# A change to a kernel

A Trainium2 kernel in Tile. Each change is traced through the code before it is run; then its result is given, and at the end why.

## The inputs

From the reference program:

~~~python
D_MODEL = 1024
BATCH = 1
SEQ = 1024
DEPTH = 1
DSA_PATTERNS = ((128, 1), (512, 4), (2048, 16))
DSA_GROUPS = 3
DSA_HEADS = 8
DSA_HEAD_DIM = 64
DSA_WIDTH = DSA_HEADS * DSA_HEAD_DIM
DSA_BLOCK = 128
ROPE_THETA = 10000.0
GDN_HEADS = 8
GDN_KEY_DIM = 64
GDN_VAL_DIM = 64
GDN_K_WIDTH = GDN_HEADS * GDN_KEY_DIM
GDN_V_WIDTH = GDN_HEADS * GDN_VAL_DIM
GDN_CONV = 4
GDN_CHUNK = 64
NORM_EPS = 1e-6
IN_SIZES = (
    DSA_GROUPS * 3 * DSA_WIDTH,
    DSA_WIDTH,
    2 * GDN_K_WIDTH + GDN_V_WIDTH,
    GDN_V_WIDTH,
    GDN_HEADS,
    GDN_HEADS,
    D_MODEL,
    D_MODEL,
)
IN_WIDTH = sum(IN_SIZES)
kernel_name = 'hybrid_dilated_attn_gated_deltanet_block'
_drawn_inputs = setup_inputs
def setup_inputs(seed: int = 0) -> dict:
    key = jax.random.key(seed)
    ks = jax.random.split(key, 12)
    f32 = jnp.float32
    x = jax.random.normal(ks[0], (BATCH, SEQ, D_MODEL), f32)
    norm_w = 1.0 + 0.05 * jax.random.normal(ks[1], (DEPTH, D_MODEL), f32)
    w_in = jax.random.normal(ks[2], (DEPTH, D_MODEL, IN_WIDTH), f32) * D_MODEL ** -0.5
    conv_w = jax.random.normal(ks[3], (DEPTH, GDN_CONV, 2 * GDN_K_WIDTH + GDN_V_WIDTH), f32) * GDN_CONV ** -0.5
    a_log = jnp.log(jax.random.uniform(ks[4], (DEPTH, GDN_HEADS), f32, 1.0, 16.0))
    dt_bias = 0.5 * jax.random.normal(ks[5], (DEPTH, GDN_HEADS), f32)
    gdn_norm_w = 1.0 + 0.05 * jax.random.normal(ks[6], (DEPTH, GDN_VAL_DIM), f32)
    w_up_a = jax.random.normal(ks[7], (DEPTH, DSA_WIDTH, D_MODEL), f32) * DSA_WIDTH ** -0.5
    w_up_b = jax.random.normal(ks[8], (DEPTH, GDN_V_WIDTH, D_MODEL), f32) * GDN_V_WIDTH ** -0.5
    w_out = jax.random.normal(ks[9], (DEPTH, D_MODEL, D_MODEL), f32) * D_MODEL ** -0.5
    final_norm_w = 1.0 + 0.05 * jax.random.normal(ks[10], (D_MODEL,), f32)
    return {'x': x, 'norm_w': norm_w, 'w_in': w_in, 'conv_w': conv_w, 'a_log': a_log,
            'dt_bias': dt_bias, 'gdn_norm_w': gdn_norm_w, 'w_up_a': w_up_a, 'w_up_b': w_up_b,
            'w_out': w_out, 'final_norm_w': final_norm_w}
def setup_inputs(seed=0):
    import zlib
    import numpy as np
    out = dict(_drawn_inputs(seed))
    spreads = {}
    factors = {'gdn_norm_w': 3.654}
    for name, (base, spread) in spreads.items():
        noise = np.random.default_rng([zlib.crc32(name.encode()), seed]).standard_normal(out[name].shape)
        drawn = base * np.exp(spread * noise) if base else spread * noise
        out[name] = jnp.asarray(drawn.astype(out[name].dtype))
    for name, factor in factors.items():
        out[name] = (out[name] * factor).astype(out[name].dtype)
    return out
~~~

## The kernel

This version passes the check below. Parts that the changes do not touch are left out, as marked.

~~~python
from contextlib import ExitStack
import numpy as np
import concourse.bass as bass
import concourse.tile as tile
from concourse import mybir
from concourse._compat import with_exitstack
F32 = mybir.dt.float32
F16 = mybir.dt.float16
BF16 = mybir.dt.bfloat16
AF = mybir.ActivationFunctionType
ALU = mybir.AluOpType
AX = mybir.AxisListType
PSUM = bass.MemoryType.PSUM
S = 1024
D = 1024
KT = 8
EPS = 1e-6
H_SCALE = 16.0
W_SCALE = 256.0
P_SCALE = 1.0 / (H_SCALE * W_SCALE)
NEG = -1.0e30
U_ATT = 0
U_GDN = 18
# ... lines 24 to 29 stand in the diff
ATT_PACE = (2, 2, 1)
ATT_PACE_LAST = (2, 1, 1)
V_LAG = 14
K_LAG = 4
# ... lines 34 to 39 stand in the diff
    return U_ATT + (g * 2 + hs) * 3 + what
def gdn_unit(hb, what):
    return U_GDN + hb * 3 + what
@with_exitstack
def hybrid_block(ctx: ExitStack, tc: tile.TileContext, A):
    nc = tc.nc
    V, SC, PE, GP = nc.vector, nc.scalar, nc.tensor, nc.gpsimd
    def STT(out, in0, scalar, in1, op0, op1, eng=None):
        (eng or V).scalar_tensor_tensor(out, in0, scalar, in1, op0=op0, op1=op1)
    def TT(out, in0, in1, op, eng=None):
        (eng or V).tensor_tensor(out, in0, in1, op)
    ctx.enter_context(tc.manual_schedule(engines={nc.tensor.engine}))
    base = ctx.enter_context(tc.tile_pool(name="base", bufs=1))
    ps = ctx.enter_context(tc.tile_pool(name="ps", bufs=1, space=PSUM))
    def bank(tag, bufs):
        return ps.tile([128, 512], F32, name=f"ps_{tag}", tag=tag, bufs=bufs)
    start = [ctx.enter_context(ExitStack()) for _ in range(2)]
    wst = ctx.enter_context(tc.tile_pool(name="wst", bufs=1))
# ... lines 58 to 96 left out
    h_hi = base.tile([128, KT, S], F16, name="h_hi", tag="h_hi")
    h_lo = base.tile([128, KT, S], F16, name="h_lo", tag="h_lo")
    nw16 = base.tile([128, KT], F32, name="nw16")
    V.tensor_scalar(nw16, normw, H_SCALE, None, op0=ALU.mult)
    first = base.tile([128, 1], F32, name="first")
    SC.activation(first, epsc, AF.Sqrt)
    def load_w(src, c, n=256, eng=None):
        st = wst.tile([128, 4, n], F32, name="wstage", tag="wstage", bufs=2)
        (eng or nc.gpsimd).dma_start(out=st, in_=src[:, 4 * c:4 * c + 4])
        return st
    def w_hi(st, hi, c):
# ... lines 108 to 115 stand in the diff
        ks = list(ks)
        for i, k in enumerate(ks):
            PE.matmul(out, lhsT=wh(k), rhs=mh(k), start=first and i == 0, stop=False, skip_group_check=True)
            PE.matmul(out, lhsT=wh(k), rhs=ml(k), start=False, stop=False, skip_group_check=True)
            PE.matmul(out, lhsT=wl(k), rhs=mh(k), start=False, stop=last and i == len(ks) - 1,
                      skip_group_check=True)
            yield
    def mm3(*a, **kw):
        for _ in mm3_steps(*a, **kw):
            pass
    def proj(w, ct, hf, out):
        hi, lo = w
        p = bank("mm", 3)
        cs, ts = slice(ct * 128, ct * 128 + 128), slice(hf * 512, hf * 512 + 512)
        n = 0
        for _ in mm3_steps(p, (lambda k: hi[:, k, cs], lambda k: lo[:, k, cs]),
                           (lambda k: h_hi[:, k, ts], lambda k: h_lo[:, k, ts])):
            n += 1
            if n == KT:
                out(p)
            yield
# ... lines 137 to 143 stand in the diff
            self.late.append((self.now + n, fn))
        def split(self, st, hi, lo, c):
            w_hi(st, hi, c)
            w_lo(st, hi, lo, c)
        def fetch(self, src, tiles, at):
            for c in range(2):
                with tc.high_priority():
                    st = load_w(src, c)
                if at:
# ... lines 153 to 176 stand in the diff
            for fn in due:
                fn()
            return True
        def tick(self, n, limit=None):
            for _ in range(n):
                if limit in self.done or not self.step():
                    break
        def until(self, name):
            while name not in self.done:
                assert self.step()
# ... lines 187 to 192 stand in the diff
    def add_squares(i, acc, c):
        eng = GP
        for k in (4 * c, 4 * c + 2):
            dst = acc if k == 0 else sp.tile([128, 2, 256], F32, name="sq", tag="sq", bufs=2)
            SC.activation(dst, xs[i][:, k:k + 2], AF.Square)
            if k:
                TT(acc, acc, dst, ALU.add, eng)
        if c:
            TT(acc[:, 0], acc[:, 0], acc[:, 1], ALU.add, eng)
# ... lines 202 to 220 left out
    def split_h(i, c, n=4):
        for k in range(4 * c, 4 * c + 4, n):
            x, hl = xs[i][:, k:k + n], [h[:, k:k + n, i * 256:i * 256 + 256] for h in (h_hi, h_lo)]
            SC.copy(hl[0], x)
            TT(hl[1], x, hl[0], ALU.subtract)
    def quarter(p, w, ct, i):
        cs, ts = slice(ct * 128, ct * 128 + 128), slice(i * 256, i * 256 + 256)
# ... lines 228 to 234 left out
        SC.activation(s0, s0, AF.Identity, bias=epsc, scale=1.0 / D)
        SC.activation(s1, s1, AF.Sqrt, bias=s0, scale=1.0 / D)
# ... lines 237 to 246 left out
    def split_rows(t, pts, cs=(0, 1)):
        for c in cs:
            p = pts[c].rearrange("p (k n) -> p k n", k=4)
            hi, lo = [h[:, 4 * c:4 * c + 4, t * 128:t * 128 + 128] for h in (h_hi, h_lo)]
            SC.activation(hi, p, AF.Copy, scale=H_SCALE)
            STT(lo, p, H_SCALE, hi, ALU.mult, ALU.subtract)
    def rows_product(ps_, w, t, c):
        ts = slice(t * 128, t * 128 + 128)
# ... lines 255 to 260 left out
    src = [A["w"][att_unit(2, 0, i)] for i in range(2)]
# ... lines 262 to 274 left out
    with tc.manual_schedule(engines={nc.vector.engine, nc.scalar.engine}):
        wq, wk = w_first
# ... lines 277 to 337 left out
        for ct in range(2):
# ... lines 339 to 341 left out
    o2 = ctx.enter_context(tc.tile_pool(name="o2", bufs=1))
    oT = {}
    def new_oT(br, ct, pool):
        n = 2 if ct < 2 else 3
        oT[br, ct] = pool.tile([128, S], F32, name=f"oT{br}{ct}", tag=f"oT{br}{n}", bufs=n)
# ... lines 347 to 351 left out
    kp = kp_.enter_context(tc.tile_pool(name="keys", bufs=1, side="right"))
    kT = [kp.tile([128, 16, 64], F32, name=f"kT{c}") for c in range(4)]
# ... lines 354 to 362 left out
    def rope_evict(p, ct, offset=None):
        with tc.high_priority(offset=offset):
# ... lines 365 to 367 left out
    def rope_half(g, pt, hf, ab, offset=0):
        d = DIL[g]
        ts = slice(hf * 512, hf * 512 + 512)
        with tc.high_priority(offset=offset):
# ... lines 372 to 394 left out
        def gen(w):
            pt = rope_tiles()
            pieces = pieces_of(tiles(), what)
            for hf in range(2):
                ab = []
                def out(p):
                    ab.append(rope_evict(p, len(ab)))
                    if len(ab) == 2:
                        rope_half(g, pt, hf, ab)
                        if hf == 1:
                            rope_out(pt, pieces)
                for ct in range(2):
                    yield from proj(w, ct, hf, out)
# ... lines 408 to 446 left out
        def gen(w):
            wh, wl = w
            Vh = ap.tile([128, 8, 256], F16, name="Vh", tag="Vh", bufs=2)
            Vl = ap.tile([128, 8, 256], F16, name="Vl", tag="Vl", bufs=2)
            tiles().extend([Vh, Vl])
            for jj in range(4):
                p = bank("mm", 3)
                for u in range(2):
                    j = 2 * jj + u
                    for i, _ in enumerate(mm3_steps(
                            p[:, u * 256:u * 256 + 256], (lambda k: tok(g, h_hi, k, j), lambda k: tok(g, h_lo, k, j)),
                            (lambda k: wh[:, k], lambda k: wl[:, k]), first=(u == 0))):
                        if u == 1 and i == KT - 1:
                            with tc.high_priority():
                                vh = Vh[:, 2 * jj:2 * jj + 2].rearrange("p a b -> p (a b)")
                                vl = Vl[:, 2 * jj:2 * jj + 2].rearrange("p a b -> p (a b)")
                                SC.activation(vh, p, AF.Copy, scale=H_SCALE * P_SCALE)
                                STT(vl, p, H_SCALE * P_SCALE, vh, ALU.mult, ALU.subtract)
                        if i % 2:
                            yield
        return gen
    cexp = 0.125 / (H_SCALE * H_SCALE)
    def att_run(g, hs, ts, pace):
        Q, K, Kl, Vh, Vl = ts
        steps = [(j, par) for j in range(8) for par in range(2)]
# ... lines 472 to 483 left out
                osbs[j] = ap.tile([128, 264], F32, name="osb", tag="osb", bufs=3)
# ... lines 485 to 506 left out
        def turn(s):
# ... lines 508 to 515 left out
            th = ap.tile([128, 512], F16, name="th", tag="th", bufs=2)
            tl = ap.tile([128, 512], F16, name="tl", tag="tl", bufs=2)
# ... lines 518 to 521 left out
        def values(s):
# ... lines 523 to 525 left out
            th, tl = ths.pop(s)
            if par == 0:
                pos[j] = bank("O", 1)
            po = pos[j]
# ... lines 530 to 543 left out
            osb = osbs.pop(j)
# ... lines 545 to 567 left out
    def combine(hs, j, osb):
        rows = slice(j * 128, j * 128 + 128)
# ... lines 570 to 581 left out
        SC.activation(f, sml, AF.Exp, scale=-1.0)
# ... lines 583 to 589 left out
        for i, src in ((1, og[:, 0, :256]), (2, og[:, 1, :256]), (0, osb[:, :256])):
# ... lines 591 to 594 left out
        def turn_out():
            pt = bank("G", 2)
            for c in range(2):
                PE.transpose(pt[:, c * 128:c * 128 + 128], acc[:, c * 128:c * 128 + 128], ident)
            for c in range(2):
                SC.copy(oT["a", 2 * hs + c][:, rows], pt[:, c * 128:c * 128 + 128])
        return turn_out
    wba = wst.tile([128, 4, 256], F32, name="wba", tag="wstage", bufs=2)[:, 0, :128].rearrange("p (k c) -> p k c", c=16)
    nc.gpsimd.dma_start(out=wba, in_=A["w_ba"])
    wbas = base.tile([128, KT, 32], F16, name="wbas", tag="diag", bufs=1)
    SC.activation(wbas[:, :, 0:16], wba, AF.Copy, scale=W_SCALE)
    STT(wbas[:, :, 16:32], wba, W_SCALE, wbas[:, :, 0:16], ALU.mult, ALU.subtract)
# ... lines 607 to 614 stand in the diff
                    def take(p):
# ... lines 616 to 634 stand in the diff
        def get():
            if s not in tiles:
                tiles[s] = list(qk_tiles())
            return tiles[s]
        return get
    for s in sets:
        src = [A["w"][att_unit(*s, i)] for i in range(3)]
        if s != sets[0]:
            feed.add(("q",) + s, src[0], rope_unit(s[0], tiles_of(s), 0))
            feed.add(("k",) + s, src[1], rope_unit(s[0], tiles_of(s), 1))
        feed.add(("v",) + s, src[2], v_unit(s[0], tiles_of(s)))
        if s == (0, 0):
# ... lines 647 to 652 stand in the diff
                new_oT("a", 2 * s[1] + c, o2)
        feed.tick(ATT_LEAD if s != sets[0] else 24)
        pace = {sets[0]: (2, 1, 1), sets[-2]: (3, 2, 2)}.get(s, ATT_PACE)
        feed.run(att_run(*s, tiles[s], pace), limit=("v",) + nxt)
    feed.until(("v",) + sets[-1])
    ropex.close()
    o3 = ctx.enter_context(tc.tile_pool(name="o3", bufs=1))
    for c in range(2):
        new_oT("a", 2 + c, o3)
    pctx = ctx.enter_context(ExitStack())
    pp_ = pctx.enter_context(tc.tile_pool(name="gpre", bufs=1))
    gpool[:] = pp_, "gst"
    def conv_unit(hb, what, dst_of, then=None):
        def gen(w):
            for c in range(2):
# ... lines 668 to 670 left out
                for hf in range(2):
                    def take(p):
                        with tc.high_priority():
                            xc = pp_.tile([128, 515], F32, name="xc", tag="xc", bufs=2)
                            if hf == 0:
                                V.memset(xc[:, 0:3], 0.0)
                            else:
                                V.tensor_copy(xc[:, 0:3], last[0][:, 512:515])
                            SC.copy(xc[:, 3:515], p)
                            a = pp_.tile([128, 512], F32, name="ca", tag="ca", bufs=2)
                            SC.activation(a, p, AF.Copy, scale=cw[:, cidx, 3:4])
                            for j in (2, 1, 0):
                                STT(a, xc[:, j:j + 512], cw[:, cidx, j:j + 1], a, ALU.mult, ALU.add)
                            th = pp_.tile([128, 512], F32, name="cth", tag="cth", bufs=1)
                            SC.activation(th, a, AF.Tanh)
                            if hb == 0:
                                STT(dst[:, 8 * hf:8 * hf + 8].rearrange("p c i -> p (c i)"), th, 1.0, a,
                                    ALU.add, ALU.mult)
                            else:
                                dv = dst[:, 8 * hf:8 * hf + 8].rearrange("p (t c) i -> p t c i", c=2)
                                tv, av = [x.rearrange("p (t c i) -> p t c i", c=2, i=64) for x in (th, a)]
                                for b in range(2):
                                    STT(dv[:, :, b], tv[:, :, 1 - b], 1.0, av[:, :, 1 - b], ALU.add, ALU.mult)
                        last.append(xc)
                        if hf == 1 and then:
                            then(c, dst)
# ... lines 697 to 699 left out
        for hb in hbs:
# ... lines 701 to 705 left out
    for hb in range(2):
        conv_unit(hb, 1, lambda c, hb=hb: kT[2 * hb + c])
# ... lines 708 to 728 left out
    SC.activation(tmpa, tmpa, AF.Exp, scale=-1.0)
    SC.activation(tmpa, tmpa, AF.Ln, bias=onec)
# ... lines 731 to 741 left out
    for c2 in range(2):
# ... lines 743 to 753 left out
    SC.copy(hi4, pg[:, 192:256].rearrange("p (a t h) -> p a t h", a=2, t=8))
    ggf = gg.rearrange("p t h -> p (t h)")
    PE.matmul(pg[:, 0:64], lhsT=upto, rhs=ggf, start=False, stop=True, skip_group_check=True)
    PE.matmul(pg[:, 64:128], lhsT=later, rhs=ggf, start=False, stop=True, skip_group_check=True)
    SC.activation(eG.rearrange("p t h -> p (t h)"), pg[:, 0:64], AF.Exp)
    by_chunk(eGs, eG)
    SC.activation(eGl.rearrange("p t h -> p (t h)"), pg[:, 64:128], AF.Exp)
    SC.activation(dec.rearrange("p t c q -> p (t c q)"), pg[:, 128:192], AF.Exp)
# ... lines 762 to 786 stand in the diff
        if post != 1.0:
            V.tensor_scalar(dst, dst, post, None, op0=ALU.mult)
    def heads_h2(x):
        return x.rearrange("p t (q e) -> p t e q", e=2)
    def decay(hb):
        gh = heads_h2(gg[:, :, 4 * hb:4 * hb + 4])
        for t in range(8):
            gm = p2_.tile([128, 2, 2, 64], F32, name="gm", tag="gm", bufs=2)
# ... lines 795 to 813 left out
    def sumsq(hb, src, dst, take=None):
        for t0 in range(0, 8, 2):
            p = bank("S", 2)
            for t in (0, 1):
                for c in range(2):
                    o = (2 * t + c) * 128
                    PE.transpose(p[:, o:o + 128],
                                 src[2 * hb + c][:, 2 * (t0 + t):2 * (t0 + t) + 2].rearrange("p c i -> p (c i)"), ident)
            if take:
                take(hb, t0, p)
            with tc.high_priority():
                SC.activation(p, p, AF.Square)
                V.tensor_reduce(dst[:, t0:t0 + 2], p.rearrange("p (t h c) -> p t h c", t=2, c=64), AX.X, ALU.add)
            feed.tick(2)
    def pairs(hb, src, dst):
        for t0 in (0, 4):
            for h2 in range(2):
                p = bank("G", 2)
                rows = slice(64 * h2, 64 * h2 + 64)
                for tt in range(4):
                    for c in range(2):
                        for c2 in range(2):
                            ch = 2 * (t0 + tt) + c2
                            o = (tt * 2 + c) * 64
                            PE.matmul(p[64 * c2:64 * c2 + 64, o:o + 64], lhsT=kT[2 * hb + c][rows, ch],
                                      rhs=src[2 * hb + c][rows, ch], start=(tt == 0 and c == 0), stop=True,
                                      skip_group_check=True)
                fl = lambda x: x[:, t0:t0 + 4, h2].rearrange("p t q i -> p t (q i)")
                with tc.high_priority():
                    TT(fl(dst), p.rearrange("p (t m) -> p t m", t=4), fl(E[hb]), ALU.mult)
                feed.tick(2)
# ... lines 845 to 896 left out
    def merge(hb, u_d, t_d):
        U = MT[hb]
# ... lines 899 to 906 left out
        def left(t):
# ... lines 908 to 914 left out
            Y = p2_.tile([128, 4, 32], F32, name="Y", tag="Y", bufs=MERGE_LAG + 1)
# ... lines 916 to 922 left out
        def right(t, Y):
# ... lines 924 to 935 left out
        for t in range(8 + MERGE_LAG):
            if t < 8:
                Ys[t] = left(t)
            feed.tick(2 if t in (0, 8) else 1)
            if t >= MERGE_LAG:
                right(t - MERGE_LAG, Ys.pop(t - MERGE_LAG))
                feed.tick(1)
    def values(hb):
        def then(c, vT):
            h0 = 4 * hb + 2 * c
            def turn(t0):
                p = bank("O", 1)
# ... lines 948 to 956 stand in the diff
    for hb in range(2):
# ... lines 958 to 964 stand in the diff
        decay(hb)
    for hb in range(2):
        feed.until(("gdn", hb, 1))
        feed.tick(K_LAG)
        side.append(keys_side(hb))
        with tc.high_priority(offset=-SOLVE_LATER):
# ... lines 971 to 1031 stand in the diff
        return slice(64 * b, 64 * b + 64)
    order = [(hb, j) for j in range(4) for hb in range(2)]
    for t in range(8):
# ... lines 1035 to 1042 stand in the diff
            ch = 2 * t + c2
# ... lines 1044 to 1054 stand in the diff
                    for e in range(2):
# ... lines 1056 to 1074 stand in the diff
            feed.tick(PACE[1])
            pS = [bank("G", 2), bank("G", 2)]
            for q in range(2):
                for hb, e in ((0, 0), (1, 1), (0, 1), (1, 0)):
                    r, c = rows(c2 ^ hb), 2 * hb + q
                    PE.matmul(pS[hb][rows(e), q * 64:q * 64 + 64], lhsT=kdec[r, 2 * c + e], rhs=vn[r, c2, 2 * q + e],
                              start=(q == 0), stop=True, skip_group_check=True)
            with tc.high_priority():
                for hb in range(2):
                    sv = Sb[:, 2 * hb:2 * hb + 2]
                    TT(sv, sv, hv(pS[hb][:, :128]), ALU.add)
            feed.tick(PACE[2])
        po = bank("G", 2)
# ... lines 1088 to 1100 stand in the diff
    SC.activation(fac, fac, AF.Sqrt, bias=epsc)
    V.reciprocal(fac, fac)
    TT(fac, fac, rqf, ALU.mult)
    for t in range(8):
        TT(ob[:, t], ob[:, t], bc(fac[:, t], 64), ALU.mult)
    feed.tick(OB_LAG)
    for hf in range(2):
        for ct in range(4):
            ts = slice(hf * 512, hf * 512 + 512)
            ps2 = [bank("G", 2), bank("S", 2)]
            hb, h0 = ct // 2, ct % 2 * 2
            for t in range(4):
                for b in range(2):
                    c2 = b ^ hb
                    PE.transpose(ps2[b][:, 64 * t:64 * t + 64],
                                 ob[rows(b), 4 * hf + t, 4 * c2 + h0:4 * c2 + h0 + 2].rearrange("p h v -> p (h v)"),
                                 ident[rows(b), rows(b)])
            zv = zs[ct][:, ts].rearrange("p (t c i) -> p t c i", c=2, i=64)
            for b in range(2):
                zc = zv[:, :, b ^ hb]
                STT(zc, ps2[b][:, :256].rearrange("p (t i) -> p t i", i=64), gnw, zc, ALU.mult, ALU.mult)
            n = osp["b", ct] if ("b", ct) in osp else fpb.tile([128, 2, S], F16, name=f"osb{ct}", tag="oTb", bufs=5)
            osp["b", ct] = n
            sc = 0.5 * P_SCALE * H_SCALE
# ... lines 1125 to 1139 stand in the diff
    wo_hi = fp2.tile([128, KT, D], F16, name="wo_hi")
    wo_lo = fp2.tile([128, KT, D], F16, name="wo_lo")
    def up_unit(u):
        def gen(w):
            wh, wl = w
            for c in range(2):
                dt = 2 * u + c
                cs = slice(c * 128, c * 128 + 128)
# ... lines 1148 to 1151 left out
                for hf in range(2):
                    ts = slice(hf * 512, hf * 512 + 512)
                    for bi, br in enumerate("ab"):
                        p = bank("S", 2) if bi == 0 else bank("mm", 3)
                        for i, _ in enumerate(mm3_steps(
                                p, (lambda k: wh[:, k, cs], lambda k: wl[:, k, cs]),
                                (lambda k: osp[br, k - 4 * bi][:, 0, ts], lambda k: osp[br, k - 4 * bi][:, 1, ts]),
                                ks=range(4 * bi, 4 * bi + 4))):
# ... lines 1160 to 1204 left out
def _constants():
# ... lines 1206 to 1226 left out
    blk = np.where((k <= q) & ((q - k) % 2 == 0), 0.0, NEG)
    amask = np.concatenate([prev, diag, blk], axis=1)
    return cons, np.ascontiguousarray(tabs.astype(f)), np.ascontiguousarray(amask.astype(f))
def _columns():
    units = []
    for g in range(3):
        for hs in range(2):
            for what in range(3):
                b = g * 1536 + what * 512
                heads = [b + h * 64 for h in range(4 * hs, 4 * hs + 4)]
                if what < 2:
                    units.append([h + d for h in heads for d in range(32)] + [h + d for h in heads for d in range(32, 64)])
                else:
                    units.append(list(range(b + hs * 256, b + hs * 256 + 256)))
    for hb in range(2):
        for what in range(3):
            b = 5120 + what * 512 + hb * 256
            units.append(list(range(b, b + 256)))
# ... lines 1245 to 1250 stand in the diff
    cons, tabs, amask = _constants()
    rows = lambda v: np.broadcast_to(np.asarray(v).reshape(1, -1), (128, np.asarray(v).size))
    cons = np.concatenate([
        np.eye(128, dtype=np.float32),
        np.asarray(norm_w)[0].reshape(KT, 128).T,
        cons,
        np.asarray(conv_w)[0].reshape(4, 12, 128).transpose(2, 1, 0).reshape(128, 48),
        rows(np.asarray(a_log)[0]),
        rows(np.asarray(dt_bias)[0]),
        np.tile(np.asarray(gdn_norm_w)[0], 2).reshape(128, 1),
    ], axis=1)
    wk = w_in.reshape(KT, 128, -1)
    w = np.stack([wk[:, :, cols].transpose(1, 0, 2) for cols in _columns()])
    up = np.concatenate([np.asarray(w_up_a)[0], np.asarray(w_up_b)[0]], axis=0)
    unit = lambda m: m.reshape(KT, 128, 4, 256).transpose(2, 1, 0, 3)
    return {
        "xT": c(x.T.reshape(KT, 128, 4, 256).transpose(2, 1, 0, 3)[2:]),
        "x": c(x),
        "cons": c(cons),
        "nwr": c(rows(norm_w)),
# ... lines 1271 to 1276 stand in the diff
        "fnw": c(rows(final_norm_w)),
    }
def kernel(**inputs):
    import concourse.bacc as _bacc
    from concourse.bass_utils import run_bass_kernel_spmd as _run
    arrays = _layout(**inputs)
    nc = _bacc.Bacc("TRN2", target_bir_lowering=False, num_devices=1)
    aps = {n: nc.dram_tensor(f"in_{n}", a.shape, mybir.dt.from_np(a.dtype), kind="ExternalInput").ap()
# ... lines 1285 to 1290 left out
~~~

## The check

Each version is built for the chip and then run in the instruction-level simulator with its race detector on. The run must end, and the outputs must be finite and agree with the reference within bounds. A version can fail by a data race, a semaphore race, a deadlock, NaN or inf, wrong values, a read of memory that it has not written, or a refusal by the build. The simulator fills memory that was never written with NaN and refuses most reads of bytes that still belong to an earlier tile. Tile gives a tile its slot at its first write; tiles of one tag take their slots in the order in which the code first writes them, while other ready work may be reordered; a deadlock over slots is found when the kernel is built.

## Change 1, to the kernel above

~~~diff
--- before.py
+++ after.py
@@ -24,6 +24,7 @@
 U_Z = 24
 U_GATE = 28
 RUNS = 32
+RUNS7 = 28
 SOLVE_LATER = 1500
 FETCH = (8, 14)
 ATT_LEAD = 8
@@ -34,6 +35,8 @@
 Q_LAG = 10
 PACE = (4, 2, 2)
 OB_LAG = 12
+ZS = 1
+AT = 1
 MERGE_LAG = 1
 M_LAG = 12
 def att_unit(g, hs, what):
@@ -108,8 +111,10 @@
         SC.activation(hi[:, 4 * c:4 * c + 4], st, AF.Copy, scale=W_SCALE)
     def w_lo(st, hi, lo, c):
         STT(lo[:, 4 * c:4 * c + 4], st, W_SCALE, hi[:, 4 * c:4 * c + 4], ALU.mult, ALU.subtract)
+    def w_tile(n):
+        return wst.tile([128, KT, 256], F16, name=n, tag=n, bufs=2)
     def unit_tiles():
-        return [wst.tile([128, KT, 256], F16, name=n, tag=n, bufs=2) for n in ("whi", "wlo")]
+        return [w_tile(n) for n in ("whi", "wlo")]
     def mm3_steps(out, w, mov, ks=range(KT), first=True, last=True):
         wh, wl = w
         mh, ml = mov
@@ -137,7 +142,7 @@
     class Feed:
         def __init__(self):
             self.units, self.done, self.cur, self.late, self.now = [], set(), None, [], 0
-            self.w, self.fetched = {}, []
+            self.w, self.after = {}, {}
         def add(self, name, src, gen):
             self.units.append((name, src, gen))
         def later(self, n, fn):
@@ -153,24 +158,54 @@
                     self.later(at[c], lambda st=st, c=c: self.split(st, *tiles, c))
                 else:
                     self.split(st, *tiles, c)
+        def seven(self, i):
+            return i < len(self.units) and isinstance(self.units[i][1], Seven)
         def prefetch(self, i, at):
             if i < len(self.units) and i not in self.w:
                 self.w[i] = unit_tiles()
                 self.fetch(self.units[i][1], self.w[i], at)
+        def ahead(self, i):
+            if i >= len(self.units):
+                return
+            at, busy, src = RUNS7 - self.left, self.seven(i - 1), self.units[i][1]
+            if not self.seven(i):
+                if not busy:
+                    self.prefetch(i, FETCH if self.left > FETCH[1] else None)
+                elif at == 17:
+                    self.prefetch(i, (2, 5))
+            elif not busy:
+                at += RUNS - RUNS7
+                if at == 0:
+                    src.load()
+                elif at in (12, 18):
+                    src.split(at // 18)
+            elif at == 1:
+                src.load()
+            elif at in (9, 17, 25):
+                src.split(at // 8 - 1)
         def step(self):
             if self.cur is None:
                 if len(self.done) == len(self.units):
                     return False
                 i = len(self.done)
-                self.prefetch(i, None)
-                self.cur, self.left = self.units[i][2](self.w[i]), RUNS
-            self.prefetch(len(self.done) + 1, FETCH if self.left > FETCH[1] else None)
+                if self.seven(i):
+                    src = self.units[i][1]
+                    for n in range(4):
+                        src.split(n)
+                    self.cur, self.left = self.units[i][2](src.blocks), RUNS7
+                else:
+                    self.prefetch(i, None)
+                    self.cur, self.left = self.units[i][2](self.w[i]), RUNS
+            self.ahead(len(self.done) + 1)
             next(self.cur)
             self.left -= 1
             if self.left == 0:
                 assert next(self.cur, "end") == "end"
-                self.done.add(self.units[len(self.done)][0])
+                name = self.units[len(self.done)][0]
+                self.done.add(name)
                 self.cur = None
+                if name in self.after:
+                    self.after[name]()
             self.now += 1
             due = [fn for n, fn in self.late if n <= self.now]
             self.late = [x for x in self.late if x[0] > self.now]
@@ -187,6 +222,65 @@
         def run(self, main, limit=None):
             for n in main:
                 self.tick(n, limit)
+    class Seven:
+        PAIRS = (((0, 0), (1, 0)), ((1, 2), (0, 1)), ((1, 1), (0, 2)), ((1, 3),))
+        def __init__(self, i):
+            self.src, self.blocks, self.loaded, self.split_done = A["w7"][i], [], False, 0
+        def load(self):
+            if self.loaded:
+                return
+            self.loaded = True
+            dma = nc.gpsimd.dma_start
+            with tc.high_priority():
+                self.st = [wst.tile([128, 4, 256], F32, name="wstage", tag="wstage", bufs=2)
+                           .rearrange("p a b -> p (a b)").rearrange("p (s n) -> p s n", n=512) for _ in range(2)]
+                sums = w7pool[0].tile([128, 4, 512], F32, name="wsum", tag="wsum", bufs=1)
+                dma(out=sums, in_=self.src[:, 3:7])
+                dma(out=self.st[0], in_=self.src[:, 0:2])
+                dma(out=self.st[1][:, 0:1], in_=self.src[:, 2:3])
+                dma(out=sums, in_=self.src[:, 7:11], accum_op=ALU.add)
+                dma(out=sums[:, 2:4], in_=self.src[:, 11:13], accum_op=ALU.add)
+                dma(out=sums[:, 3:4], in_=self.src[:, 13:14], accum_op=ALU.add)
+            self.sums = sums
+        def split(self, n):
+            if n < self.split_done:
+                return
+            self.load()
+            self.split_done = n + 1
+            t = w_tile(("whi", "wlo")[n % 2]).rearrange("p k c -> p (k c)").rearrange("p (b l n) -> p b l n", l=2, n=512)
+            for b, (kind, j) in enumerate(self.PAIRS[n]):
+                st = self.sums[:, j] if kind else self.st[j // 2][:, j % 2]
+                SC.activation(t[:, b, 0], st, AF.Copy, scale=W_SCALE)
+                STT(t[:, b, 1], st, W_SCALE, t[:, b, 0], ALU.mult, ALU.subtract)
+                self.blocks.append([t[:, b, x].rearrange("p (k c) -> p k c", c=128) for x in (0, 1)])
+    w7pool = []
+    mov7 = {}
+    def seven_products(blocks, out):
+        x, q = bank("mm", 3), bank("mm", 3)
+        def product(n, p, first=False):
+            hi, lo = mov7[n]
+            w = blocks[n]
+            return mm3_steps(p, (lambda k: w[0][:, k], lambda k: w[1][:, k]), (hi, lo), ks=range(4), first=first)
+        def then(steps, fn):
+            for i, _ in enumerate(steps):
+                if i == 3:
+                    with tc.high_priority():
+                        fn()
+                yield
+        y, rest = [], []
+        def seed_y():
+            y.append(bank("mm", 3))
+            SC.copy(y[0], x)
+        def keep():
+            rest.append(w7pool[1].tile([128, 512], F32, name="x7", tag="x7", bufs=1))
+            SC.copy(rest[0], q)
+        yield from then(product(0, x, True), seed_y)
+        yield from then(product(1, q, True), keep)
+        yield from then(product(2, x), lambda: SC.copy(q, x))
+        yield from then(product(3, y[0]), lambda: out(0, 0, y[0], None))
+        yield from then(product(4, q), lambda: out(1, 1, q, rest[0]))
+        yield from then(product(5, x), lambda: out(1, 0, x, rest[0]))
+        yield from then(product(6, q), lambda: out(0, 1, q, None))
     feed = Feed()
     rr = base.tile([128, 8], F32, name="rr")
     diag = base.tile([128, 2, 128], F32, name="diag", tag="diag", bufs=1)
@@ -607,8 +701,10 @@
     sig = {}
     gsp = {}
     gpool = [rp, "ro"]
-    def gate_unit(i, out):
+    def gate_unit(i, out, seven=None):
         br, u = ("a", i) if i < 4 else ("b", i - 4)
+        def gen7(w):
+            yield from seven_products(w, lambda c, hf, p, rest: out(br, 2 * u + c, hf, p, rest))
         def gen(w):
             for c in range(2):
                 for hf in range(2):
@@ -616,19 +712,36 @@
                         with tc.high_priority():
                             out(br, 2 * u + c, hf, p)
                     yield from proj(w, c, hf, take)
-        feed.add(("gate", i), A["w"][U_GATE + i], gen)
-    def gate_spill(br, dt, hf, p):
-        if hf == 0:
+        if seven is None:
+            feed.add(("gate", i), A["w"][U_GATE + i], gen)
+        else:
+            feed.add(("gate", i), Seven(seven), gen7)
+    def gate_spill(br, dt, hf, p, rest=None):
+        if (br, dt) not in gsp:
             gsp[br, dt] = tc.dram_tile([128, S], F32, name=f"gsp{br}{dt}")
         t = gpool[0].tile([128, 512], F32, name="gst", tag=gpool[1], bufs=2)
+        if rest is not None:
+            STT(t, p, -1.0, rest, ALU.mult, ALU.subtract)
+            p = t
         SC.activation(t, p, AF.Tanh, scale=0.5 * P_SCALE)
         nc.sync.dma_start(out=gsp[br, dt][:, hf * 512:hf * 512 + 512], in_=t)
-    def gate_keep(pool, tag, bufs):
-        def f(br, dt, hf, p):
-            if hf == 0:
-                sig[br, dt] = pool().tile([128, S], F32, name=f"sg{br}{dt}", tag=tag, bufs=bufs)
-            SC.activation(sig[br, dt][:, hf * 512:hf * 512 + 512], p, AF.Tanh, scale=0.5 * P_SCALE)
-        return f
+    hs_d = tc.dram_tile([2, 128, 2, 4, S], F16, name="hs_d")
+    def sums_of_h(k):
+        def halves(x):
+            return [x[:, :512], x[:, 512:]]
+        wk = [kT[2 * (k % 2) + i].rearrange("p c i -> p (c i)") for i in range(2)]
+        for i in range(2):
+            TT(wk[i], h_hi[:, 4 * i + k], h_lo[:, 4 * i + k], ALU.add)
+        (x11, x12), (x21, x22) = halves(wk[0]), halves(wk[1])
+        TT(x11, x11, x12, ALU.subtract)
+        TT(x12, x22, x12, ALU.subtract)
+        STT(x22, x22, -1.0, x11, ALU.mult, ALU.subtract)
+        STT(x21, x22, -1.0, x21, ALU.mult, ALU.subtract)
+        for i in range(2):
+            hl = ap.tile([128, 2, S], F16, name="hl", tag="hl", bufs=1)
+            SC.copy(hl[:, 0], wk[i])
+            TT(hl[:, 1], wk[i], hl[:, 0], ALU.subtract)
+            nc.sync.dma_start(out=hs_d[i, :, :, k], in_=hl)
     sets = [(g, hs) for g in (2, 1, 0) for hs in range(2)]
     tiles = {}
     def tiles_of(s):
@@ -647,6 +760,9 @@
             gate_unit(0, gate_spill)
     rope_first(2, w_first, [pieces_of(tiles_of(sets[0])(), i) for i in range(2)])
     for s, nxt in zip(sets, sets[1:]):
+        if sets.index(s) < 4:
+            with tc.high_priority(offset=-SOLVE_LATER):
+                sums_of_h(sets.index(s))
         feed.until(("v",) + s)
         if s[0] == 0:
             for c in range(2):
@@ -762,25 +878,32 @@
     feed.tick(ATT_LEAD)
     feed.run(att_run(*sets[-1], tiles[sets[-1]], ATT_PACE_LAST))
     att.close()
+    gs_ = ctx.enter_context(ExitStack())
+    gs = gs_.enter_context(tc.tile_pool(name="gsmall", bufs=1, side="right"))
+    w7pool.append(gs)
     gctx = ctx.enter_context(ExitStack())
     gp = gctx.enter_context(tc.tile_pool(name="gdn", bufs=1, side="right"))
     p2_ = pctx.enter_context(tc.tile_pool(name="gpre2", bufs=1))
     def bc(x, n):
         return x[..., None].to_broadcast(list(x.shape) + [n])
+    E, MT = [], []
+    for hb in range(2):
+        E.append(gp.tile([128, 8, 2, 2, 64], F32, name=f"E{hb}"))
+        MT.append(gp.tile([128, 8, 2, 2, 64], F32, name=f"MT{hb}"))
     qT = [gp.tile([128, 16, 64], F32, name=f"qT{c}") for c in range(4)]
-    E = [gp.tile([128, 8, 2, 2, 64], F32, name=f"E{hb}") for hb in range(2)]
-    MT = [gp.tile([128, 8, 2, 2, 64], F32, name=f"MT{hb}") for hb in range(2)]
-    Sb = gp.tile([128, 4, 64], F32, name="Sb")
+    Sb = gs.tile([128, 4, 64], F32, name="Sb")
     GP.memset(Sb, 0.0)
-    Rv = gp.tile([128, 8, 8, 64], F32, name="Rv")
-    kss = gp.tile([128, 8, 4], F32, name="kss")
-    rk = gp.tile([128, 8, 8], F32, name="rk")
-    rq = gp.tile([128, 8, 8], F32, name="rq")
-    brk = gp.tile([128, 8, 8], F32, name="brk")
-    bgk = gp.tile([128, 8, 8], F32, name="bgk")
-    rks = gp.tile([128, 8, 2, 4], F32, name="rks")
-    rqs = gp.tile([128, 8, 2, 4], F32, name="rqs")
-    bgks = gp.tile([128, 8, 2, 4], F32, name="bgks")
+    rv_d = tc.dram_tile([8, 128, 8, 64], F32, name="rv_d")
+    q_d = tc.dram_tile([4, 128, 16, 64], F32, name="q_d")
+    ua_d = [[tc.dram_tile([128, 8, 256], F32, name=f"{n}_d{hb}") for hb in range(2)] for n in "ua"]
+    kss = gs.tile([128, 8, 4], F32, name="kss")
+    rk = gs.tile([128, 8, 8], F32, name="rk")
+    rq = gs.tile([128, 8, 8], F32, name="rq")
+    brk = gs.tile([128, 8, 8], F32, name="brk")
+    bgk = gs.tile([128, 8, 8], F32, name="bgk")
+    rks = gs.tile([128, 8, 2, 4], F32, name="rks")
+    rqs = gs.tile([128, 8, 2, 4], F32, name="rqs")
+    bgks = gs.tile([128, 8, 2, 4], F32, name="bgks")
     def rnorm(dst, ssum, post):
         SC.activation(ssum, ssum, AF.Sqrt, bias=epsc)
         V.reciprocal(dst, ssum)
@@ -948,9 +1071,11 @@
                 for tt in range(4):
                     PE.transpose(p[:, tt * 128:tt * 128 + 128],
                                  vT[:, 2 * (t0 + tt):2 * (t0 + tt) + 2].rearrange("p c i -> p (c i)"), ident)
+                rv = p2_.tile([128, 4, 2, 64], F32, name="rv", tag="rv", bufs=2)
                 with tc.high_priority():
-                    TT(Rv[:, t0:t0 + 4, h0:h0 + 2], p.rearrange("p (t h v) -> p t h v", t=4, v=64),
+                    TT(rv, p.rearrange("p (t h v) -> p t h v", t=4, v=64),
                        bc(beta[:, t0:t0 + 4, h0:h0 + 2], 64), ALU.mult)
+                nc.sync.dma_start(out=rv_d[t0:t0 + 4, :, h0:h0 + 2].rearrange("t p h v -> p t h v"), in_=rv)
             feed.later(V_LAG, lambda: turn(0))
             feed.later(V_LAG + 3, lambda: turn(4))
         conv_unit(hb, 2, lambda c: p2_.tile([128, 16, 64], F32, name="vT", tag="vT", bufs=2), then)
@@ -958,7 +1083,8 @@
         values(hb)
         gate_unit(3 + hb, gate_spill)
     for hb in range(2):
-        conv_unit(hb, 0, lambda c, hb=hb: qT[2 * hb + c])
+        conv_unit(hb, 0, lambda c, hb=hb: qT[2 * hb + c],
+                  lambda c, q, hb=hb: nc.sync.dma_start(out=q_d[2 * hb + c], in_=q))
     gate_unit(5, gate_spill)
     side, solved = [], []
     for hb in range(2):
@@ -971,61 +1097,90 @@
             solved.append(solve(hb, *side[hb]))
     feed.until(("gdn", 1, 2))
     feed.tick(M_LAG)
-    merge(0, *solved[0])
-    for hb in range(2):
-        feed.until(("gdn", hb, 0))
-        if hb:
-            merge(1, *solved[1])
-        else:
-            feed.tick(Q_LAG)
-        pairs(hb, qT, E[hb])
-        sumsq(hb, qT, rq[:, :, 4 * hb:4 * hb + 4])
-    feed.until(("gate", 5))
-    assert not feed.late
-    at, U = E, MT
-    pctx.close()
-    cctx = ctx.enter_context(ExitStack())
-    cp = cctx.enter_context(tc.tile_pool(name="chain", bufs=1, side="right"))
-    fp = ctx.enter_context(tc.tile_pool(name="fin", bufs=1))
-    fpb = ctx.enter_context(tc.tile_pool(name="finb", bufs=1))
     osp = {}
     zs = {}
+    late = []
     def z_unit(br, u, take):
         def gen(w):
-            for c in range(2):
-                for hf in range(2):
-                    def out(p):
-                        take(br, 2 * u + c, hf, p)
-                    yield from proj(w, c, hf, out)
-        feed.add(("z", br, u), A["w"][U_Z + 2 * (br == "b") + u], gen)
-    def z_silu(out, p):
-        with tc.high_priority():
-            th = fp.tile([128, 512], F32, name="zt", tag="zt", bufs=1)
-            SC.activation(th, p, AF.Tanh, scale=0.5 * P_SCALE)
-            STT(out, th, 1.0, p, ALU.add, ALU.mult)
-    def z_now(br, ct, hf, p):
+            yield from seven_products(w, lambda c, hf, p, rest: take(br, 2 * u + c, hf, p, rest))
+        i = 2 * (br == "b") + u
+        feed.add(("z", br, u), Seven(i), gen)
+    def z_silu(out, p, rest):
+        fp = late[0]
+        th = fp.tile([128, 512], F32, name="zt", tag="zt", bufs=1)
+        if rest is not None:
+            STT(out, p, -1.0, rest, ALU.mult, ALU.subtract)
+            p = out
+        SC.activation(th, p, AF.Tanh, scale=0.5 * P_SCALE)
+        STT(out, th, 1.0, p, ALU.add, ALU.mult)
+    def z_now(br, ct, hf, p, rest):
         ts = slice(hf * 512, hf * 512 + 512)
-        gate = fp.tile([128, 512], F32, name="zs", tag="zs", bufs=2)
-        z_silu(gate, p)
+        gate = late[0].tile([128, 512], F32, name="zs", tag="zs", bufs=ZS)
+        z_silu(gate, p, rest)
         STT(gate, gate, 0.5 * P_SCALE * H_SCALE, oT[br, ct][:, ts], ALU.mult, ALU.mult)
-        if hf == 0:
+        if (br, ct) not in osp:
             pool, n = (o2, 2) if ct in (1, 2) else (o3, 3)
             osp[br, ct] = pool.tile([128, 2, S], F16, name=f"os{br}{ct}", tag=f"oT{br}{n}", bufs=n)
         n = osp[br, ct]
         SC.copy(n[:, 0, ts], gate)
         TT(n[:, 1, ts], gate, n[:, 0, ts], ALU.subtract)
-    def z_keep(br, ct, hf, p):
-        if hf == 0:
-            zs[ct] = fpb.tile([128, S], F32, name=f"zb{ct}", tag="oTb", bufs=5)
-        z_silu(zs[ct][:, hf * 512:hf * 512 + 512], p)
+    def z_keep(br, ct, hf, p, rest):
+        if ct not in zs:
+            zs[ct] = late[1].tile([128, S], F32, name=f"zb{ct}", tag="oTb", bufs=5)
+        z_silu(zs[ct][:, hf * 512:hf * 512 + 512], p, rest)
     for u in range(2):
         z_unit("a", u, z_now)
     for u in range(2):
         z_unit("b", u, z_keep)
-    gpool[:] = fp, "gst"
-    gate_unit(6, gate_spill)
-    oss = gp.tile([128, 8, 8], F32, name="oss")
-    ob = Rv
+    for i in (6, 7):
+        gate_unit(i, gate_spill, i - 2)
+    def spill(x, hb, src):
+        for t0 in (0, 4):
+            nc.sync.dma_start(out=ua_d[x][hb][:, t0:t0 + 4],
+                              in_=src[hb][:, t0:t0 + 4].rearrange("p t e q i -> p t (e q i)"))
+    h = (h_hi, h_lo)
+    hsum = {}
+    def load_sums():
+        for n, (i, c) in ((1, (0, 1)), (2, (1, 1)), (5, (1, 0))):
+            hsum[n] = [fp.tile([128, 4, 512], F16, name=f"hsum{n}", tag="big", bufs=6) for _ in range(2)]
+            for x in range(2):
+                nc.sync.dma_start(out=hsum[n][x], in_=hs_d[i, :, x, :, 512 * c:512 * c + 512])
+    def last_sum():
+        for x in range(2):
+            nc.sync.dma_start(out=h[x][:, 0:4, 512:1024], in_=hs_d[0, :, x, :, 0:512])
+        def quarter_of(k0, t0):
+            return [lambda k, x=x: h[x][:, k0 + k, t0:t0 + 512] for x in range(2)]
+        for n, q in ((0, (0, 0)), (3, (4, 0)), (4, (0, 512)), (6, (4, 512))):
+            mov7[n] = quarter_of(*q)
+        for n, tl in hsum.items():
+            mov7[n] = [lambda k, x=x: x[:, k] for x in tl]
+    feed.after["gate", 5] = last_sum
+    merge(0, *solved[0])
+    spill(0, 0, MT)
+    for hb in range(2):
+        feed.until(("gdn", hb, 0))
+        if hb:
+            merge(1, *solved[1])
+            spill(0, 1, MT)
+            assert not feed.late
+            pctx.close()
+            fp = ctx.enter_context(tc.tile_pool(name="fin", bufs=1))
+            w7pool.append(fp)
+            late.append(fp)
+            gpool[:] = fp, "gst"
+            load_sums()
+        else:
+            feed.tick(Q_LAG)
+        pairs(hb, qT, E[hb])
+        spill(1, hb, E)
+        sumsq(hb, qT, rq[:, :, 4 * hb:4 * hb + 4])
+    feed.until(("gate", 5))
+    gctx.close()
+    cctx = ctx.enter_context(ExitStack())
+    cp = cctx.enter_context(tc.tile_pool(name="chain", bufs=1, side="right"))
+    fpb = ctx.enter_context(tc.tile_pool(name="finb", bufs=1))
+    late.append(fpb)
+    oss = gs.tile([128, 8, 8], F32, name="oss")
     def hv(x):
         return x.rearrange("p (h v) -> p h v", v=64)
     def rows(b):
@@ -1035,8 +1190,20 @@
         if t == 1:
             rnorm(rq, rq, 0.125)
             by_chunk(rqs, rq)
+        rvt = cp.tile([128, 8, 64], F32, name="rvt", tag="rvt", bufs=2)
+        nc.sync.dma_start(out=rvt, in_=rv_d[t])
+        U = cp.tile([128, 2, 2, 2, 64], F32, name="U", tag="U", bufs=2)
+        at = cp.tile([128, 2, 2, 2, 64], F32, name="at", tag="at", bufs=AT)
         kdec = cp.tile([128, 8, 64], F32, name="kdec", tag="kdec", bufs=2)
+        qt = cp.tile([128, 4, 2, 64], F32, name="qt", tag="qt", bufs=2)
+        for hb in range(2):
+            nc.sync.dma_start(out=U[:, hb].rearrange("p e q i -> p (e q i)"), in_=ua_d[0][hb][:, t])
         nc.sync.dma_start(out=kdec, in_=kd_d[t])
+        nc.sync.dma_start(out=qt, in_=q_d[:, :, 2 * t:2 * t + 2].rearrange("c p s i -> p c s i"))
+        for hb in range(2):
+            nc.sync.dma_start(out=at[:, hb].rearrange("p e q i -> p (e q i)"), in_=ua_d[1][hb][:, t])
+        if t == 0:
+            ob = cp.tile([128, 8, 8, 64], F32, name="ob")
         oq = cp.tile([128, 2, 4, 64], F32, name="oq", tag="oq", bufs=1)
         vn = cp.tile([128, 2, 4, 64], F32, name="vn", tag="vn", bufs=2)
         for c2 in range(2):
@@ -1044,11 +1211,12 @@
             z = cp.tile([128, 4, 64], F32, name="z", tag="z", bufs=1)
             if ch:
                 pkq = [bank("S", 2), bank("S", 2)]
-                for i, src in enumerate((kT, qT)):
+                for i in range(2):
                     for j in range(2):
                         for n, (e, hb) in enumerate(((0, 0), (1, 1), (0, 1), (1, 0))):
                             b, c, o = c2 ^ hb, 2 * hb + j, (2 * i + j) * 64
-                            PE.matmul(pkq[e][rows(b), o:o + 64], lhsT=src[c][rows(e), 2 * t + b], rhs=Sb[rows(e), c],
+                            src = qt[rows(e), c, b] if i else kT[c][rows(e), 2 * t + b]
+                            PE.matmul(pkq[e][rows(b), o:o + 64], lhsT=src, rhs=Sb[rows(e), c],
                                       start=(i == 0 and j == 0), stop=True, skip_group_check=True)
                 ov, bv, ev = oq[:, c2], bgks[:, t, c2], eGs[:, t, c2]
                 with tc.high_priority():
@@ -1056,19 +1224,19 @@
                         TT(z[:, e::2], hv(pkq[e][:, :128]), bc(bv[:, e::2], 64), ALU.mult)
                     for hb in range(2):
                         r = rows(c2 ^ hb)
-                        TT(z[r], Rv[r, t, 4 * hb:4 * hb + 4], z[r], ALU.subtract)
+                        TT(z[r], rvt[r, 4 * hb:4 * hb + 4], z[r], ALU.subtract)
                 for e in range(2):
                     TT(ov[:, e::2], hv(pkq[e][:, 128:256]), bc(ev[:, e::2], 64), ALU.mult)
                 TT(Sb, Sb, bc(dec[:, t, c2], 64), ALU.mult)
             else:
                 GP.memset(oq[:, 0], 0.0)
                 for hb in range(2):
-                    SC.copy(z[rows(hb)], Rv[rows(hb), 0, 4 * hb:4 * hb + 4])
+                    SC.copy(z[rows(hb)], rvt[rows(hb), 4 * hb:4 * hb + 4])
             feed.tick(PACE[0])
             pvn = bank("O", 1)
             for n, (hb, j) in enumerate(order):
                 r = rows(c2 ^ hb)
-                PE.matmul(pvn[r, j * 64:j * 64 + 64], lhsT=U[hb][r, t, j % 2, j // 2], rhs=z[r, j],
+                PE.matmul(pvn[r, j * 64:j * 64 + 64], lhsT=U[r, hb, j % 2, j // 2], rhs=z[r, j],
                           start=(n < 2), stop=True, skip_group_check=True)
             with tc.high_priority():
                 TT(vn[:, c2], hv(pvn[:, :256]), bc(rks[:, t, c2], 64), ALU.mult)
@@ -1088,13 +1256,13 @@
         for c2 in range(2):
             for n, (hb, j) in enumerate(order):
                 r, o = rows(c2 ^ hb), (4 * c2 + j) * 64
-                PE.matmul(po[r, o:o + 64], lhsT=at[hb][r, t, j % 2, j // 2], rhs=vn[r, c2, j],
+                PE.matmul(po[r, o:o + 64], lhsT=at[r, hb, j % 2, j // 2], rhs=vn[r, c2, j],
                           start=(c2 == 0 and n < 2), stop=True, skip_group_check=True)
         oq, obt = oq.rearrange("p c h v -> p (c h) v"), ob[:, t]
         TT(obt, oq, hv(po), ALU.add)
         SC.activation(oq, obt, AF.Square)
         V.tensor_reduce(oss[:, t], oq, AX.X, ALU.add)
-    fac = gp.tile([128, 8, 8], F32, name="fac")
+    fac = gs.tile([128, 8, 8], F32, name="fac")
     rqf = rqs.rearrange("p t c h -> p t (c h)")
     TT(fac, rqf, rqf, ALU.mult)
     STT(fac, fac, 1.0 / 64.0, oss, ALU.mult, ALU.mult)
@@ -1125,15 +1293,15 @@
             SC.activation(n[:, 0, ts], zs[ct][:, ts], AF.Copy, scale=sc)
             STT(n[:, 1, ts], zs[ct][:, ts], sc, n[:, 0, ts], ALU.mult, ALU.subtract)
             feed.tick(2)
-    feed.until(("gate", 6))
+    feed.until(("gate", 7))
     cctx.close()
-    gctx.close()
+    gs_.close()
     kp_.close()
     fp2 = ctx.enter_context(tc.tile_pool(name="fin2", bufs=1))
-    NR = 10
-    gate_unit(7, gate_keep(lambda: fp2, "sgk", 2))
-    for br, dt in sorted(gsp, key=lambda x: x[::-1]):
-        sig[br, dt] = fp2.tile([128, S], F32, name=f"sg{br}{dt}", tag="sg2", bufs=NR)
+    NR = 8
+    for n, (br, dt) in enumerate(sorted(gsp, key=lambda x: x[::-1])):
+        pool, tag, bufs = (fp, "big", 6) if NR <= n < NR + 6 else (fp2, "sg2", NR)
+        sig[br, dt] = pool.tile([128, S], F32, name=f"sg{br}{dt}", tag=tag, bufs=bufs)
         nc.sync.dma_start(out=sig[br, dt], in_=gsp[br, dt])
     m_hi = base.tile([128, KT, S], F16, name="m_hi", tag="h_hi")
     m_lo = base.tile([128, KT, S], F16, name="m_lo", tag="h_lo")
@@ -1245,6 +1413,11 @@
     for b, n in ((4608, 2), (6656, 2), (7184, 8)):
         units += [list(range(b + u * 256, b + u * 256 + 256)) for u in range(n)]
     return units
+def _seven(w):
+    blk = {f"{i + 1}{j + 1}": w[:, 4 * j:4 * j + 4, 128 * i:128 * i + 128].reshape(128, 512)
+           for i in range(2) for j in range(2)}
+    order = "11 12 22  11 21 11 11  21 22 21 21  22 22  12".split()
+    return np.stack([blk[n] for n in order], axis=1)
 def _layout(x, norm_w, w_in, conv_w, a_log, dt_bias, gdn_norm_w, w_up_a, w_up_b, w_out, final_norm_w):
     c = np.ascontiguousarray
     x, w_in = np.asarray(x)[0], np.asarray(w_in)[0]
@@ -1271,6 +1444,7 @@
         "tabs": tabs,
         "amask": amask,
         "w": c(w),
+        "w7": c(np.stack([_seven(w[u]) for u in (U_Z, U_Z + 1, U_Z + 2, U_Z + 3, U_GATE + 6, U_GATE + 7)])),
         "w_ba": c(wk[:, :, 7168:7184].transpose(1, 0, 2)),
         "w_up": c(unit(up)),
         "w_out": c(unit(np.asarray(w_out)[0])),
~~~

### Trace

1. The diff, in order.
- Constants: `RUNS7 = 28`, `ZS = 1`, `AT = 1`. `w_tile` is factored out of `unit_tiles` (tags `whi`/`wlo`, bufs 2).
- `Feed`: `ahead`, `after`, and a 28-step path for `Seven` units.
- `Seven`: reuses `wstage`, adds `wsum` (bufs 1), accumulating DMAs and `PAIRS`.
- `seven_products`: three `mm` banks plus `x7`.
- `gate_unit`/`gate_spill`: take `rest`, and the half order changes.
- `sums_of_h`: uses `kT` as scratch, tag `hl`, DRAM `hs_d`.
- Pools: `gs` is added. `Rv`, `qT`, `E` and `MT` spill to `rv_d`, `q_d` and `ua_d`, with per-`t` reloads `rvt`, `U`, `at`, `qt`.
- z units: `z_now`/`z_keep` run through `seven_products`; `zs` tag bufs go from 2 to `ZS`.
- `load_sums`/`last_sum`: tag `big` (6) and an overwrite of part of `h_hi`/`h_lo`.
- Tail: all gates are spilled, `NR = 8`. Host: `_seven`, input `w7`.

2. Weight sums. `order` has 14 entries: 0..2 = 11,12,22; 3..6 = 11,21,11,11; 7..10 = 21,22,21,21; 11..12 = 22,22; 13 = 12. After the adds, `sums` = {11+21, 21+22, 11+21+22, all four}. `PAIRS` gives blocks: W11, W11+W21, W11+W21+W22, W12, W21+W22, W22, all. The three accumulating DMAs overlap in bytes, but they are issued from `nc.gpsimd`. The Trainium skill's DMA page says accumulation needs the GpSimd path and that one accumulate must wait for an earlier one's semaphore. All target the tile `sums`, so Tile orders them by write-after-write.

3. Moving sums, writing B for h. `x11` becomes B11−B12, `x12` becomes B22−B12, `x22` becomes −(B22+B11−B12), and `x21` becomes B22+B11−B12−B21. `hsum` 1 = (0,1) = B22−B12, 2 = (1,1), 5 = (1,0). `last_sum` puts B11−B12 over B12, which is `mov7[4]`. The others are 0 = B11, 3 = B21, 6 = B22. Each product finds its partner.

4. Do the outputs hold? `x` = W11·B11 + (W11+W21+W22)·x22. Output (1,1) is −q−rest:
- W11: −B11+B22+B11−B12−B22+B12 = 0.
- W21: B22+B11−B12+B12−B11−B22+B12 = B12.
- W22: B22.

Output (1,0) gives W21·B11+W22·B21. Output (0,1) gives W11·B12+W12·B22, with the W21 and W22 terms zero. Output (0,0) is `y[0]` = W11·B11+W12·B21. The algebra is right.

5. Seeded accumulation. `SC.copy(y[0], x)` is followed by `product(3, y[0])` with start False. The Trainium skill's PSUM page says ScalarE writes leave the written bits alone, so the add happens only where an earlier matmul set them. The preceding `mm` tenants are `proj` outputs of gates and gdn units, which write all 512 columns on 128 partitions, so the bits are set in every `mm` slot. `x` and `q` were themselves fully written. This closes.

6. Step counts. Seven products times four yields is 28 = `RUNS7`. `then` fires at i == 3, after the fourth k. Weight slots: split 0 of the next unit comes at 9, after blocks 0,1 end at step 8; split 1 at 17 (blocks 2,3 end at 16); split 2 at 25 (24); split 3 at the next start. `whi`/`wlo` with two slots each suffice. `wsum` is reloaded at 1, after the current unit's split 3. Closed.

7. Is `w7pool[1]` there before `keep` needs it? After gdn (1,0), `merge(1)` ticks 2+7+2+8 = 19 with `MERGE_LAG` 1, then `fp` opens. `pairs` and `sumsq` add 8+8, for 35 ticks in all. Gate 5 takes 32, so z("a",0) gets 3 steps, before its first `fn` at step 4. `load_sums` and `fp` already exist. Closed.

8. Now `z_now` with the new half order. `seven_products` calls `out(0, 0)`, `out(1, 1)`, `out(1, 0)`, `out(0, 1)`. Before, the order was (0,0), (0,1), (1,0), (1,1). Does any tile depend on the old order? `osp[br, ct]` takes `pool, n = (o2, 2) if ct in (1, 2) else (o3, 3)` with `tag=f"oT{br}{n}"`, shared with the `oT` tiles it replaces.
Tag `oTa2` in `o2` has 2 slots, holding oT[a,0] and oT[a,1] from `new_oT("a", 2 * s[1] + c, o2)` at s = (0,0). Tag `oTa3` in `o3` has 3 slots, holding oT[a,2] and oT[a,3], with one free.

9. Trips of z("a",0):
- (ct 0, hf 0): gate 1 is computed and reads oT[a,0] columns 0:512. osp[a,0] takes the free `oTa3` slot. Gate 1 is released.
- (ct 1, hf 1): gate 2 takes the only `zs` slot. The STT reads oT[a,1] columns 512:1024. `SC.copy(n[:, 0, ts], gate)` is the first write of osp[a,1], which needs an `oTa2` slot. Both are held: oT[a,0] has its hf 1 read still to come, and oT[a,1] its hf 0 read.
- (ct 1, hf 0): gate 3 is first written by `STT(out, p, -1.0, rest, ...)` and needs the `zs` slot held by gate 2.
- (ct 0, hf 1): gate 4 comes behind gate 3 in the same tag.

10. Can the scheduler escape by reordering? Gate 2 is released only after `TT(n[:, 1, ts], gate, n[:, 0, ts])`, which writes osp[a,1]. That slot needs the last read of oT[a,0] (gate 4's STT) or of oT[a,1] (gate 3's STT). Each needs a `zs` slot, and `ZS = 1`. The cycle is gate 3 → gate 2 → osp[a,1] → oT[a,1] → gate 3. It consists of data dependencies and slot counts, so no priority breaks it. The old order escaped because both oT[a,0] reads came before osp[a,1]'s first write. This one is a fault, met when slots are assigned.

11. Remaining places. `z_keep` allocates in `oTb` with 5 slots for 4 `zs` tiles, and is unaffected by half order. `gate_spill` allocates DRAM on first sight of (br, dt), so half order does not matter. Reloads `U`, `at`, `qt` and `rvt` follow their DRAM writers by tracked dependencies; `U[r, hb, j % 2, j // 2]` matches the (e q i) layout spilled. `big` gets 6 tiles in `load_sums` and 6 in the tail (16 gates: n = 8..13), the latter after the products have read the former. The space total cannot be formed, since many tiles lie in omitted lines.

12. Weighing. Algebra, written bits and weight slots hold. The slot cycle in z("a",0) is certain on every schedule and is found while building. The only rival is a space refusal, for which the printed lines give no figure. Expected: a deadlock over the `oTa2` and `zs` slots.

Verdict before the run: it deadlocks (chance of passing: 5 in 100).

### Result

The version deadlocked.

~~~text
DeadlockException: Deadlock detected!
Tile sga4_12566 (needed by I-12567, InstDMACopy from kernel.py::1305) is waiting for a slot of tag 'big' of pool 'fin' (bufs=6); all of that tag's slots are held by hsum1_10400, hsum1_10401, hsum2_10404, hsum2_10405, hsum5_10408, hsum5_10409.
Tile kdec_11221 (needed by I-11225, InstDMACopy from kernel.py::1201) is waiting for a slot of tag 'kdec' (without tag= or offset=, a tile's tag is its name) of pool 'chain' (bufs=2); all of that tag's slots are held by kdec_10790, kdec_11013.
Tile at_11012 (needed by I-11019, InstDMACopy from kernel.py::1204) is waiting for a slot of tag 'at' (without tag= or offset=, a tile's tag is its name) of pool 'chain' (bufs=1); all of that tag's slots are held by at_10789.
Tile zs_10860 (needed by I-10862, InstTensorScalarPtr from kernel.py::51) is waiting for a slot of tag 'zs' (without tag= or offset=, a tile's tag is its name) of pool 'fin' (bufs=1); all of that tag's slots are held by zs_10829.
Tile osa1_10835 (needed by I-10836, InstTensorCopy from kernel.py::1125) is waiting for a slot of tag 'oTa2' of pool 'o2' (bufs=2); all of that tag's slots are held by oTa0_5353, oTa1_5354.
Tile whi_11057 (needed by I-11058, InstActivation from kernel.py::253) is waiting for a slot of tag 'whi' (without tag= or offset=, a tile's tag is its name) of pool 'wst' (bufs=2); all of that tag's slots are held by whi_10662, whi_10883.
Tile wstage_11322 (needed by I-11326, InstDMACopy from kernel.py::239) is waiting for a slot of tag 'wstage' (without tag= or offset=, a tile's tag is its name) of pool 'wst' (bufs=2); all of that tag's slots are held by wstage_10938, wstage_10939.
Tile qt_11443 (needed by I-11447, InstDMACopy from kernel.py::1202) is waiting for a slot of tag 'qt' (without tag= or offset=, a tile's tag is its name) of pool 'chain' (bufs=2); all of that tag's slots are held by qt_11014, qt_11222.
[cut]
~~~

## Trying a fix

Steps 9 and 10 found it: zs_10860 is gate 3, waiting for zs_10829, gate 2 (bufs=1); osa1_10835 is osp[a,1], waiting for oTa0_5353 and oTa1_5354. One repair is to free `zs` without needing osp[a,1]: store products in oT, adding no bytes.

~~~diff
--- before.py
+++ after.py
@@ -1118,11 +1118,12 @@
         gate = late[0].tile([128, 512], F32, name="zs", tag="zs", bufs=ZS)
         z_silu(gate, p, rest)
-        STT(gate, gate, 0.5 * P_SCALE * H_SCALE, oT[br, ct][:, ts], ALU.mult, ALU.mult)
+        prod = oT[br, ct][:, ts]
+        STT(prod, gate, 0.5 * P_SCALE * H_SCALE, prod, ALU.mult, ALU.mult)
         if (br, ct) not in osp:
             pool, n = (o2, 2) if ct in (1, 2) else (o3, 3)
             osp[br, ct] = pool.tile([128, 2, S], F16, name=f"os{br}{ct}", tag=f"oT{br}{n}", bufs=n)
         n = osp[br, ct]
-        SC.copy(n[:, 0, ts], gate)
-        TT(n[:, 1, ts], gate, n[:, 0, ts], ALU.subtract)
+        SC.copy(n[:, 0, ts], prod)
+        TT(n[:, 1, ts], prod, n[:, 0, ts], ALU.subtract)
     def z_keep(br, ct, hf, p, rest):
         if ct not in zs:
~~~

Each gate ends at its STT, so gates 3 and 4 run. osp[a,0] then takes both halves of oT[a,0], whose slot serves osp[a,1]; the next unit closes likewise: osp[a,2] follows oT[a,1], and osp[a,3] follows oT[a,2]. Values and space totals stay the same. The tail's overlapping waits for `big`, `kdec` and `at` look downstream, but the message is cut, and a second fault in the chain or the spills could still show. Chance of passing: 77 in 100.

The patched version passed the check.

The run confirms that storing the products in `oT` cures the slot cycle for the check, with `ZS = 1` kept; the patched version was not run on a chip. The two changed places work as one: with the products in `oT`, osp[a,1] cannot be written before both halves of oT[a,0] are split. The same patch mends z("a",1), where osp[a,3] meets full `oTa3` slots. The pass also shows that no second fault stops the tail.

## Why change 1 failed

The deciding rule is the stated check's: a tile gets its slot at its first write, and a slot is free again only after the last use of its holder, so pieces that hold every slot of a scratch tag must not wait for reads that need a slot of that tag. Before the change `z_now` received both halves of ct 0 before ct 1, so oT[a,0] was read out before osp[a,1] was first written, and the `zs` tag had two slots.

On a chip. The build stops while the instructions are being ordered, so no program exists and nothing reaches a chip.

The trace in hindsight. The forecast was right, and steps 8 to 10 decided it. The counts of steps 6 and 7 come out the same when recounted: 28 steps per unit, 19 ticks in `merge(1)`, 35 in all. Step 5 rests partly on left-out users of the `mm` banks, and step 12 left space open; the patched version adds no tile and was built, so space was not a fault.

Step 11 passed over a second place of the same kind, z("a",1). There the second call first writes osp[a,3], whose `oTa3` slots are held by oT[a,2], oT[a,3] and osp[a,0], while oT[a,2] and oT[a,3] each still have a half to be read. The printed part of the message does not name it, and the patched version covers it with the same lines.

Two `zs` slots might also break both cycles, since the third `gate` could then read the remaining half of oT[a,1] or oT[a,3]; that costs another `zs` tile and was not run.

To carry over. When a change reorders the pieces a producer hands out, or cuts the slots of their scratch tag, while an output tile reuses the slot of an input still being read, list for each first write which reads must precede it, and whether those reads need a scratch tag all of whose slots the blocked pieces already hold.
